# A change to a kernel

A Trainium2 kernel in Tile. Each change is traced through the code before it is run; then its result is given, and at the end why.

## The inputs

From the reference program:

~~~python
D_MODEL = 1024
BATCH = 1
SEQ = 1024
DEPTH = 1
GRID_W = 64
CTX_LEN = 256
N_MIXERS = 2
N_HY_LAYERS = (DEPTH + N_MIXERS - 1) // N_MIXERS
N_ML_LAYERS = DEPTH // N_MIXERS
EPS = 1e-6
SHORT_W = 3
HY_EMB_BANDS = 16
HY_EMB_DIM = 1 + 2 * HY_EMB_BANDS
HY_FILTER_WIDTH = 64
HY_MAX_DECAY = math.log(1e-2) / 0.3
HY_MIN_DECAY = math.log(1e-2) / 1.5
ML_INNER = 2 * D_MODEL
ML_HEADS = 4
ML_HEAD_DIM = ML_INNER // ML_HEADS
ML_QKV_BLOCK = 4
ML_N_BLOCKS = ML_INNER // ML_QKV_BLOCK
ML_CHUNK = 128
ML_NORM_EPS = 1e-5
FFN_HIDDEN = 2816
kernel_name = 'hyena_mlstm_prefix_dit'
~~~

## The kernel

This version passes the check below. Parts that the changes do not touch are left out, as marked.

~~~python
import math
from contextlib import ExitStack
import numpy as np
import concourse.bass as bass
import concourse.tile as tile
from concourse import mybir
from concourse._compat import with_exitstack
F32 = mybir.dt.float32
F32R = mybir.dt.float32r
AF = mybir.ActivationFunctionType
ALU = mybir.AluOpType
PSUM = bass.MemoryType.PSUM
DRAM = bass.MemoryType.DRAM
L = 1024
D = 1024
NF = 2048
FH = 2816
NHT = FH // 128
KT = D // 128
# ... lines 20 to 34 left out
    ("ks0", 4.5, 5.625, 7.875), ("mod4", 3.75, 4.875, 6.375), ("switch", 7, 7, 7),
    ("za0", 7.875, 8.125, 8.125), ("ks1", 7.5, 11.75, 17.125), ("zb0", 9, 13.125, 16.75),
    ("za1", 16, 16.125, 17.25), ("mod3", 17.625, 17.625, 18.75), ("zb1", 17.625, 19.625, 21.875),
    ("ga0", 17.875, 20, 22.375), ("ga1", 22.875, 22.875, 22.875),
]
class Kern:
    def __init__(self, ctx, tc, a):
        self.ctx, self.tc, self.nc, self.a = ctx, tc, tc.nc, a
    def pool(self, name, **kw):
        return self.ctx.enter_context(self.tc.tile_pool(name=name, **kw))
    def mm3(self, out, lh, ll, rh, rl, start, stop):
        mm = self.nc.tensor.matmul
        mm(out=out, lhsT=lh, rhs=rh, start=start, stop=False)
        mm(out=out, lhsT=lh, rhs=rl, start=False, stop=False)
        mm(out=out, lhsT=ll, rhs=rh, start=False, stop=stop)
    def split(self, hi, lo, src):
# ... lines 51 to 57 stand in the diff
        self.wp = self.pool("wp", bufs=2)
# ... lines 59 to 64 stand in the diff
        with ExitStack() as s1:
            self.fp = s1.enter_context(tc.tile_pool(name="fp", bufs=2))
            s2 = s1.enter_context(ExitStack())
            self.sp = s2.enter_context(tc.tile_pool(name="sp", bufs=1))
            self.filter_loads()
            self.more_consts()
            self.first_loads()
# ... lines 72 to 75 left out
            self.wsplit(1)
            self.hT, self.q = {}, {}
            with tc.high_priority():
                self.first_norm(0)
            self.wsplit(2)
# ... lines 81 to 84 left out
            self.pads = [self.xtile(i, [128, L + 2], f"pad{i}") for i in range(2)]
            for p in self.pads:
                nc.vector.memset(p[:, 0:1], 0.0)
                nc.vector.memset(p[:, L + 1:L + 2], 0.0)
            self.main = self.main_gen()
            self.weave(s1, s2)
            self.qsplit(0, 4, 8)
            for cp in range(2, 4):
                self.opmm(0, 0, cp)
                self.qsplit(1, 4 * cp - 8, 4 * cp - 4)
# ... lines 95 to 101 stand in the diff
    def weave(self, s1, s2):
        def switch():
            s2.close()
            self.np_ = s1.enter_context(self.tc.tile_pool(name="np", bufs=1))
            yield 1
        nk, ns, nb = (16 + OFF[k][-1] for k in "ksb")
        na, ng = (8 + OFF[k][-1] for k in "ag")
        make = {
            "kern0": (nk, lambda: self.kern0), "mod2": (8, lambda: self.mod_gen(2, (6, 7))),
            "kern1": (nk, lambda: self.kern_gen(1)), "ks0": (ns, lambda: self.kspec_gen(0)),
            "mod4": (8, lambda: self.mod_gen(4, (7,))), "switch": (1, switch),
            "za0": (na, lambda: self.zfft_a(0)), "ks1": (ns, lambda: self.kspec_gen(1)),
            "zb0": (nb, lambda: self.zfft_b(0)), "za1": (na, lambda: self.zfft_a(1)),
            "mod3": (8, lambda: self.mod_gen(3, (2, 3))), "zb1": (nb, lambda: self.zfft_b(1)),
# ... lines 116 to 118 left out
        for i, (name, t0, tm, t1) in enumerate(PLAN):
            n = make[name][0]
            for k in range(n):
                f = 2 * (k + 1) / n
                ev.append((t0 + (tm - t0) * f if f < 1 else tm + (t1 - tm) * (f - 1), i, k, name))
        ev.sort()
        gens, m = {}, 0
        for t, _, k, name in ev:
            while m < 26 and m < t - 1e-9:
                next(self.main)
# ... lines 129 to 131 left out
            next(gens[name])
        for _ in self.main:
            pass
        for g in gens.values():
            assert next(g, None) is None
    def consts(self):
# ... lines 138 to 141 left out
        self.scl = cp.tile([128, KT], F32, name="scl")
        nc.scalar.activation(out=self.scl, in_=self.cvec, func=AF.Silu)
        self.mshift = {ch: cp.tile([128, KT], F32, name=f"mod{ch}") for ch in (0, 1, 3, 4)}
        self.invn = cp.tile([128, KT], F32, name="invn")
        dr = self.dr
        self.dk = dr.tile([16, 128, D], F32, name="dk")
        self.kd = dr.tile([16, 128, D], F32, name="kd")
# ... lines 149 to 154 stand in the diff
        eng.dma_start(out=t, in_=self.a[name])
        return t
    def more_consts(self):
        nc, a, cp = self.nc, self.a, self.cp
        self.ident = self.vec("eye", [128, 128], nc.scalar)
        self.modb = self.vec("mod_b", [128, 6, KT], nc.scalar)
        self.ng = self.vec("norm_g", [128, 2, KT], nc.scalar)
# ... lines 162 to 164 left out
        self.cw = self.vec("ffn_conv_w", [128, NHT, 9], nc.gpsimd)
        self.cb = self.vec("ffn_conv_b", [128, NHT], nc.gpsimd)
    def htile(self, k, th, hl, name, dt=F32R):
        return self.hp.tile([128, 512], dt, tag=f"h{hl}{k}_{th}", name=name)
    def ftile(self, tag, name, dt=F32, bufs=3):
        if tag in ("h", "l"):
            bufs = 4
        return self.fp.tile([128, 512], dt, tag=tag, name=name, bufs=bufs)
    def rp(self, name):
        return self.fp.tile([128, D], F32, tag="rp", name=name, bufs=4)
    def filter_loads(self):
        nc, a, sp = self.nc, self.a, self.sp
        fw = self.fp.tile([128, 512], F32, tag="az", name="fw", bufs=1)
        nc.vector.memset(fw, 0.0)
        self.fw = [fw[0:66 if i == 0 else 128, 128 * i:128 * i + 128] for i in range(3)]
        pos = self.rp("pos")
# ... lines 181 to 186 left out
        for i, n in ((1, "hy_f_w2"), (2, "hy_f_w3")):
            for h in range(2):
                pr = slice(64 * h, 64 * h + 64)
                nc.gpsimd.dma_start(out=self.fw[i][pr, pr], in_=a[n])
    def filter_late(self):
# ... lines 192 to 194 left out
        self.split(self.woh, self.wol, self.wo)
# ... lines 196 to 203 left out
    def filter_mlp(self):
# ... lines 205 to 215 left out
        nc.vector.tensor_scalar(out=fb, in0=fv[:, 0:3], scalar1=fv[:, 3:4], scalar2=None, op0=ALU.mult)
        cur = [self.pos[hf][0:66] for hf in range(2)]
        for ly, w in enumerate(self.fw):
            for hf in range(2):
                p = self.bank("ax", f"mlp{hf}{ly}")
                nc.tensor.matmul(out=p, lhsT=w, rhs=cur[hf], start=True, stop=True)
                pre = self.rp(f"pre{hf}{ly}")[:, 0:512]
                nc.scalar.activation(out=pre, in_=p, func=AF.Identity, scale=fv[:, 3:4], bias=fb[:, ly:ly + 1])
                n = self.ftile("o", f"n{hf}{ly}")
                nc.vector.tensor_scalar(out=n, in0=pre, scalar1=1.0 / (2 * math.pi), scalar2=MAGIC, op0=ALU.mult, op1=ALU.add)
                nc.vector.tensor_scalar(out=n, in0=n, scalar1=MAGIC, scalar2=None, op0=ALU.subtract)
                for c in (C1, C2):
                    nc.vector.scalar_tensor_tensor(out=pre, in0=n, scalar=-c, in1=pre, op0=ALU.mult, op1=ALU.add)
                nc.vector.tensor_scalar(out=pre, in0=pre, scalar1=PI_LO, scalar2=-PI_LO, op0=ALU.min, op1=ALU.max)
                h = self.ftile("t1", f"hs{hf}{ly}", bufs=2)
                nc.scalar.activation(out=h, in_=pre, func=AF.Sin)
                cur[hf] = h
        for hf in range(2):
            hv = cur[hf].rearrange("p (n i s) -> p n i s", n=8, i=16)
            for g in range(2):
                pr = slice(64 * g, 64 * g + 64)
                o = 64 * g + 32 * hf
                dh = self.s_h[pr, :, o:o + 32].rearrange("p i (n s) -> p n i s", n=8)
                dl = self.s_l[pr, :, o:o + 32].rearrange("p i (n s) -> p n i s", n=8)
                nc.scalar.activation(out=dh, in_=hv[pr], func=AF.Copy)
                nc.vector.tensor_tensor(out=dl, in0=hv[pr], in1=dh.bitcast(F32), op=ALU.subtract)
    def mod_gen(self, ch, tags):
        nc, a = self.nc, self.a
        acc = self.rp(f"macc{ch}") if self.fp else self.op.tile([128, D], F32, tag="macc", name=f"macc{ch}")
        for kt in range(KT):
            w = self.op.tile([128, D], F32, tag="junk", name=f"mw{ch}_{kt}") if ch == 5 else self.xtile(tags[kt % len(tags)], [128, D], f"mw{ch}_{kt}")
            nc.sync.dma_start(out=w, in_=a["mod_w"][kt * 128:kt * 128 + 128, ch * D:ch * D + D])
            if kt == 0:
                nc.vector.tensor_scalar(out=acc, in0=w, scalar1=self.scl[:, 0:1], scalar2=None, op0=ALU.mult)
            else:
                nc.vector.scalar_tensor_tensor(out=acc, in0=w, scalar=self.scl[:, kt:kt + 1], in1=acc, op0=ALU.mult, op1=ALU.add)
            if kt == KT - 1:
                if ch in (3, 4):
                    p = self.bank("ax", f"mv{ch}")
                    for j in range(KT):
                        nc.tensor.matmul(out=p[:, j:j + 1], lhsT=acc[:, j * 128:j * 128 + 128], rhs=self.ones[:, 0:1], start=True, stop=True)
                    self.mod_fin(ch, p)
                else:
                    self.mod_row(ch, acc)
            yield 1
    def mod_fin(self, ch, p):
        nc = self.nc
        t = self.mshift[ch]
        nc.vector.tensor_tensor(out=t, in0=p[:, 0:KT], in1=self.modb[:, ch], op=ALU.add)
        if ch in (1, 4):
            nc.vector.scalar_tensor_tensor(out=t, in0=t, scalar=1.0, in1=self.ng[:, ch // 4], op0=ALU.add, op1=ALU.mult)
    def mod_row(self, ch, acc):
        nc = self.nc
        b = self.rp(f"mrow{ch}") if self.fp else self.op.tile([128, D], F32, tag="junk", name=f"mrow{ch}")
        nc.sync.dma_start(out=b[0:1], in_=self.a["mod_b_row"][:, ch * D:ch * D + D])
        nc.vector.tensor_tensor(out=acc[0:1], in0=acc[0:1], in1=b[0:1], op=ALU.add)
        for h in range(2):
            hs = slice(h * 512, h * 512 + 512)
            p = self.bank("ax", f"mr{ch}{h}")
            nc.tensor.matmul(out=p, lhsT=self.ones, rhs=acc[:, hs], start=True, stop=True)
            if ch == 5:
                nc.scalar.activation(out=self.g2[:, hs], in_=p, func=AF.Copy)
                continue
            o = self.ftile("o", f"mro{ch}{h}")
            nc.scalar.activation(out=o, in_=p, func=AF.Copy)
            nc.sync.dma_start(out=self.dg[0][:, hs], in_=o)
    def mods_start(self, ch, dv):
        nc = self.nc
        ps = [self.bank("mm", f"ms{ch}{h}") for h in range(2)]
        acc = [self.ftile("hl"[h], f"msa{ch}{h}") for h in range(2)]
        pe = [kt for kt in range(KT) if kt not in dv]
        def fold():
            for h in range(2):
                nc.vector.tensor_tensor(out=acc[h][0:1], in0=ps[h][0:1], in1=acc[h][0:1], op=ALU.add)
        for kt in range(KT):
            if kt == dv[-1] > pe[-1]:
                fold()
            for h in range(2):
                wv = self.msw[ch, kt, h]
                if kt == dv[0]:
                    nc.vector.tensor_scalar(out=acc[h], in0=wv, scalar1=self.scl[:, kt:kt + 1], scalar2=None, op0=ALU.mult)
                elif kt in dv:
                    nc.vector.scalar_tensor_tensor(out=acc[h], in0=wv, scalar=self.scl[:, kt:kt + 1], in1=acc[h], op0=ALU.mult, op1=ALU.add)
                else:
                    nc.tensor.matmul(out=ps[h][0:1], lhsT=self.scl[:, kt:kt + 1], rhs=wv, start=kt == pe[0], stop=kt == pe[-1])
        if pe[-1] > dv[-1]:
            fold()
        p = self.bank("ax", f"mv{ch}")
        for h in range(2):
            for j in range(4):
                js = slice(j * 128, j * 128 + 128)
                nc.tensor.matmul(out=p[:, h * 4 + j:h * 4 + j + 1], lhsT=acc[h][:, js], rhs=self.ones[:, 0:1], start=True, stop=True)
        self.mod_fin(ch, p)
    def rstd(self, ss, n, name):
        nc, cp = self.nc, self.cp
        v = cp.tile([128, n], F32, tag="rs_v", name=name + "v", bufs=2)
        nc.vector.tensor_scalar(out=v, in0=ss, scalar1=1.0 / D, scalar2=EPS, op0=ALU.mult, op1=ALU.add)
        r = cp.tile([128, n], F32, tag="rs_r", name=name + "r", bufs=2)
        nc.scalar.activation(out=r, in_=v, func=AF.Sqrt)
        nc.vector.reciprocal(out=r, in_=r)
        t = cp.tile([128, n], F32, tag="rs_t", name=name + "t", bufs=2)
        nc.vector.tensor_tensor(out=t, in0=r, in1=r, op=ALU.mult)
        nc.vector.tensor_tensor(out=t, in0=t, in1=v, op=ALU.mult)
        nc.vector.tensor_scalar(out=t, in0=t, scalar1=-0.5, scalar2=1.5, op0=ALU.mult, op1=ALU.add)
        nc.vector.tensor_tensor(out=r, in0=r, in1=t, op=ALU.mult)
        return r
    def norm_pre(self, xs, junk, name, mid=None):
        nc, cp = self.nc, self.cp
        ss = cp.tile([128, len(xs)], F32, tag="ss", name=name + "ss", bufs=2)
        for j, (x, _) in enumerate(xs):
            nc.scalar.activation(out=junk(), in_=x, func=AF.Square, accum_out=ss[:, j:j + 1])
        if mid:
            mid()
        r = self.rstd(ss, len(xs), name)
        for j, (x, xn) in enumerate(xs):
            if x is xn and int(name[2]) * 4 + j in XA:
                nc.scalar.activation(out=xn, in_=x, func=AF.Copy, scale=r[:, j:j + 1])
                continue
            nc.vector.tensor_scalar(out=xn, in0=x, scalar1=r[:, j:j + 1], scalar2=None, op0=ALU.mult)
    def norm_T(self, xs, g, sh, dst, tmpf, name):
        nc = self.nc
        for kt in range(KT):
            p = self.bank("ax", f"{name}p{kt}")
            for j, (_, xn) in enumerate(xs):
                nc.tensor.transpose(out=p[:, j * 128:j * 128 + 128], in_=xn[:, kt * 128:kt * 128 + 128], identity=self.ident)
            t = tmpf(f"{name}t{kt}")
            if kt % 2 == 0:
# ... lines 343 to 350 stand in the diff
        for t in range(8):
            xt = self.xtile(t, [128, D], f"xin{t}")
            self.xin.append(xt)
        self.msw = {}
        n = 0
        for step in ORDER:
            if step[0] == "w":
# ... lines 358 to 361 left out
            else:
                _, ch, k0, k1 = step
                for kt in range(k0, k1):
                    for h in range(2):
                        w = self.htile(n // 4, n % 4 // 2, "hl"[n % 2], f"mw{ch}_{kt}{h}", F32)
                        n += 1
                        c0 = ch * D + h * 512
                        nc.sync.dma_start(out=w, in_=a["mod_w"][kt * 128:kt * 128 + 128, c0:c0 + 512])
                        self.msw[ch, kt, h] = w
# ... lines 371 to 373 left out
    def first_pre(self, th):
        self.norm_pre([(x, x) for x in self.xin[th * 4:th * 4 + 4]], lambda: self.sp.tile([128, D], F32, tag="kacc", name="junk"), f"n1{th}")
    def first_norm(self, th):
        nc, a = self.nc, self.a
        xt = self.xin[th * 4:th * 4 + 4]
        def dst(kt):
            h = self.htile(kt, th, "h", f"hTh{kt}_{th}")
            l = self.htile(kt, th, "l", f"hTl{kt}_{th}")
            self.hT[kt, th] = (h, l)
            return h, l
        self.norm_T([(x, x) for x in xt], self.mshift[1], self.mshift[0], dst,
                    lambda n: self.rp(n)[:, 0:512], f"n1{th}")
# ... lines 386 to 395 left out
    def kern_gen(self, hf):
# ... lines 397 to 399 left out
        acc = self.kacc
        def s0(it, d):
# ... lines 402 to 407 left out
        def s1(it, d):
# ... lines 409 to 418 left out
            if i == 0:
# ... lines 420 to 425 left out
                pc = self.bank("ax", f"pc{hf}")
# ... lines 427 to 435 left out
        def m2(it, d):
            i, hf = it
            d["p2"] = p2 = self.bank("ax", f"ka{i}{hf}")
            self.mm3(p2, self.akh, self.akl, *d["hl"], True, True)
        def s3(it, d):
            i, hf = it
            o = self.ftile("o", f"ko{i}{hf}")
            nc.scalar.activation(out=o, in_=d["p2"], func=AF.Copy)
            nc.sync.dma_start(out=self.dk[:, i * 8:i * 8 + 8, hf * 512:hf * 512 + 512], in_=o)
        yield from self.pipe(list(zip(OFF["k"], (s0, s1, s2, m2, s3))), [(i, hf) for i in range(15, -1, -1)])
    def bmat(self, name, k2):
        b = self.fp.tile([128, 256], F32R, tag="bm", name=f"{name}{k2}", bufs=4)
        self.nc.gpsimd.dma_start(out=b, in_=self.a[name][k2])
        return b[:, 0:128], b[:, 128:256]
    def kspec_gen(self, hf):
        nc = self.nc
        cs = slice(hf * 512, hf * 512 + 512)
        pair = {}
        def ld(k2, d):
            if k2 % 2 == 0:
                pair[k2] = pair[k2 + 1] = r = self.rp(f"kr{k2}{hf}").rearrange("p (k c) -> p k c", k=2)
# ... lines 457 to 459 left out
        def s1(k2, d):
            h = self.ftile("h", f"krh{k2}{hf}", F32R)
            l = self.ftile("l", f"krl{k2}{hf}", F32R)
            self.split(h, l, pair[k2][:, k2 % 2])
            d["hl"] = h, l
        def m1(k2, d):
            d["p"] = p = self.bank("ax", f"ks{k2}{hf}")
            self.mm3(p, *d["bm"], *d["hl"], True, True)
        def s2(k2, d):
            o = self.ftile("o", f"kso{k2}{hf}")
            nc.scalar.activation(out=o, in_=d["p"], func=AF.Copy)
            nc.sync.dma_start(out=self.kd[k2, :, cs], in_=o)
        yield from self.pipe(list(zip(OFF["s"], (ld, lb, s1, m1, s2))), range(16))
    def wplan(self):
        a = self.a
        seq = []
        for ct in range(8):
            seq += [(f"in{8 + ct}", a["hy_w_in"][8 + ct], None), (f"in{16 + ct}", a["hy_w_in"][16 + ct], None)]
# ... lines 478 to 486 stand in the diff
        while len(self.wraw) < min(n, len(self.wseq)):
            name, src, cp = self.wseq[len(self.wraw)]
            raw = self.wp.tile([128, D], F32, tag="raw", name="wr" + name, bufs=2)
            nc.sync.dma_start(out=raw if cp is None else raw.rearrange("p (a b) -> p a b", a=2), in_=src)
            self.wraw.append(raw)
    def wsplit(self, n):
        nc = self.nc
        while len(self.wspl) < min(n, len(self.wseq)):
            i = len(self.wspl)
            self.wload(i + 1)
            name, _, cp = self.wseq[i]
            raw = self.wraw[i]
            if name in self.late:
                i = self.late[name]
                hl = tuple([self.htile(2 * i + b, 0, hl, f"w{hl}{name}{b}") for b in range(2)] for hl in "hl")
                for b in range(2):
                    self.split(hl[0][b], hl[1][b], raw[:, b * 512:b * 512 + 512])
                self.wspl.append(hl)
                continue
            h = self.wp.tile([128, D], F32R, tag="wh", name="wh" + name, bufs=2)
            l = self.wp.tile([128, D], F32R, tag="wl", name="wl" + name, bufs=2)
            if cp is None:
                self.split(h, l, raw)
            else:
                for b in range(2):
                    bs = slice(b * 512, b * 512 + 512)
                    sc = self.invn[:, 2 * cp + b:2 * cp + b + 1]
                    nc.scalar.activation(out=h[:, bs], in_=raw[:, bs], func=AF.Copy, scale=sc)
                    nc.vector.scalar_tensor_tensor(out=l[:, bs], in0=raw[:, bs], scalar=sc, in1=h[:, bs].bitcast(F32), op0=ALU.mult, op1=ALU.subtract)
            self.wspl.append((h, l))
    def wnext(self, name):
        i = self.wi
        self.wi += 1
        assert self.wseq[i][0] == name, (self.wseq[i][0], name)
        self.wsplit(i + 1)
        self.wload(i + 3)
        self.wsplit(i + 2)
        return self.wspl[i]
    def proj(self, name, tags=("mm", "mm")):
        return self.projs([name], tags)[0]
    def projs(self, names, tags=("mm", "mm")):
        w = [self.wnext(n) for n in names]
        ps = [[self.bank(tags[h], f"{n}p{h}") for h in range(2)] for n in names]
        for h in range(2):
            for kt in range(KT):
                ks = slice(kt * 128, kt * 128 + 128)
                rh, rl = self.hT[kt, h]
                for p, (wh, wl) in zip(ps, w):
                    self.mm3(p[h], wh[:, ks], wl[:, ks], rh, rl, kt == 0, kt == KT - 1)
        return ps
    def inproj(self, ct, out, ps=None):
        nc = self.nc
        ps = ps or self.proj(f"in{ct}")
        pad = self.pads[self.npad % 2]
# ... lines 541 to 548 left out
    def main_gen(self):
# ... lines 550 to 552 left out
        for ct in range(8):
            ps = self.projs([f"in{8 + ct}", f"in{16 + ct}"]) if ct == 0 else (None, None)
            x1 = self.xtile(2, [128, L], f"x1_{ct}")
# ... lines 556 to 579 left out
    def zfft_a(self, hf):
# ... lines 581 to 583 left out
        def s0(q, d):
# ... lines 585 to 672 left out
    def gate_gen(self, hf):
# ... lines 674 to 678 left out
        def s0(ip, d):
# ... lines 680 to 701 left out
        def s3(ip, d):
            pt = d["pt"]
            if hf == 1:
                if ip == 0:
                    self.y1 = [self.np_.tile([128, L], F32, tag=f"z{c}", name=f"y1_{c}") for c in range(4)]
                for c in range(4):
                    yv = self.y1[c].rearrange("p (n i r) -> p n i r", n=16, i=8)[:, :, ip]
                    nc.scalar.activation(out=yv, in_=pt[:, c * 128:c * 128 + 128].rearrange("p (r n) -> p n r", n=16), func=AF.Copy)
                return
            for c in range(4):
                xv = self.x0[hf * 4 + c].rearrange("p (n i r) -> p n i r", n=16, i=8)[:, :, ip]
                nc.vector.tensor_tensor(out=xv, in0=pt[:, c * 128:c * 128 + 128].rearrange("p (r n) -> p n r", n=16), in1=xv, op=ALU.mult)
        yield from self.pipe(list(zip(OFF["g"], (s0, s1, m1, s2, m2, s3))), range(8))
    def qsplit(self, th, c0, c1):
        nc, q = self.nc, self.q
        ts = slice(th * 512, th * 512 + 512)
        for ct in range(c0, c1):
            x = self.x0[ct][:, ts]
            if ct >= 4:
                nc.vector.tensor_tensor(out=x, in0=x, in1=self.y1[ct - 4][:, ts], op=ALU.mult)
            h = self.htile(ct, th, "h", f"qh{ct}_{th}")
            l = self.htile(ct, th, "l", f"ql{ct}_{th}")
            self.split(h, l, x)
            q[ct, th] = (h, l)
    def opmm(self, th, dh, cp):
        if cp == 0:
            self.ops = [self.bank("mm" if dh == 0 else "ax", f"op{th}{dh}{j}") for j in range(4)]
        wh, wl = self.wnext(f"o{th}{dh}{cp}")
        for b in range(2):
            ct = 2 * cp + b
            bs = slice(b * 512, b * 512 + 512)
            qh, ql = self.q[ct, th]
            for j in range(4):
                js = slice(j * 128, j * 128 + 128)
                self.mm3(self.ops[j], qh[:, js], ql[:, js], wh[:, bs], wl[:, bs], ct == 0, ct == KT - 1)
    def outproj(self):
        nc, a, op = self.nc, self.a, self.op
        g1 = op.tile([128, D], F32, tag="bc0", name="g1")
        nc.sync.dma_start(out=g1, in_=self.dg[0])
        g1b = op.tile([128, D], F32, tag="bc1", name="g1b")
# ... lines 742 to 748 stand in the diff
                t = th * 4 + j
                nc.sync.dma_start(out=x1[j], in_=a["x"][t * 128:t * 128 + 128])
                nc.vector.tensor_tensor(out=x1[j], in0=x1[j], in1=g1b, op=ALU.add)
            def evac(j, dh):
                ds = slice(dh * 512, dh * 512 + 512)
                t = op.tile([128, 512], F32, tag="ot", name=f"ot{th}{dh}{j}", bufs=2)
                nc.vector.tensor_tensor(out=t, in0=ps[j], in1=g1[:, ds], op=ALU.mult)
                nc.vector.tensor_tensor(out=x1[j][:, ds], in0=x1[j][:, ds], in1=t, op=ALU.add)
# ... lines 757 to 759 left out
                    load(cp)
            ps = self.ops
            for cp in range(4):
                self.opmm(th, 1, cp)
                if th == 0:
                    load(cp)
                evac(cp, 0)
# ... lines 767 to 824 stand in the diff
            th, kt = divmod(len(self.uspl), NHT)
            ur = self.op.tile([128, 512], F32, tag="nt", name=f"ur{th}{kt}", bufs=2)
            nc.sync.dma_start(out=ur, in_=self.du[kt, :, th * 512:th * 512 + 512])
            h = self.htile(kt % 8, 1, "h", f"uh{th}{kt}")
# ... lines 829 to 842 stand in the diff
                js = slice(j * 128, j * 128 + 128)
                for dh in dhs:
                    for kt, uh, ul, wh, wl in kts:
# ... lines 846 to 851 stand in the diff
                self.usplit(th * NHT + kt + 3)
                uh, ul = self.uspl[th * NHT + kt]
                group.append((kt, uh, ul, wh, wl))
                if (th and kt == 0) or kt >= NHT - LAST:
                    continue
                if kt == 0:
                    for dh in (1, 0):
# ... lines 859 to 864 left out
            if th == 0:
                self.wsplit(self.wi + 2)
            for j in range(4):
                mms(j, group)
                self.finish(th, j, ps[j], g2, fg)
    late = {}
    def finish(self, th, j, ps, g2, fg):
        nc, op = self.nc, self.op
        n = f"{th}{j}"
        t = th * 4 + j
        y = op.tile([128, D], F32, tag=f"xn{j % 2}", name="y" + n)
        ss = op.tile([128, 2], F32, tag="ss2", name="ssf" + n, bufs=2)
        jk = op.tile([128, D], F32, tag="junk", name="jk" + n)
        halves = [slice(0, 512), slice(512, 1024)]
        last = th == 1 and j >= 2
        yf = y
        if last and j == 3:
            yf = op.tile([128, D], F32, tag="macc", name="yf")
        for dh, ds in enumerate(halves):
            nc.vector.tensor_tensor(out=y[:, ds], in0=ps[dh], in1=g2[:, ds], op=ALU.mult)
            nc.vector.tensor_tensor(out=y[:, ds], in0=y[:, ds], in1=self.x1[t][:, ds], op=ALU.add)
            nc.scalar.activation(out=jk[:, ds], in_=y[:, ds], func=AF.Square, accum_out=ss[:, dh:dh + 1])
            if last:
                nc.vector.tensor_tensor(out=yf[:, ds], in0=y[:, ds], in1=fg[:, ds], op=ALU.mult)
        s1 = op.tile([128, 1], F32, tag="ss1", name="sst" + n, bufs=2)
        nc.vector.tensor_tensor(out=s1, in0=ss[:, 0:1], in1=ss[:, 1:2], op=ALU.add)
        r = self.rstd(s1, 1, "rf" + n)
        o = op.tile([128, D], F32, tag=f"xn{2 + j % 2}", name="of" + n)
        dst = self.a["out"][t * 128:t * 128 + 128]
        if last:
            for dh, ds in enumerate(halves):
                if j == 3 and dh == 0:
                    nc.vector.tensor_scalar(out=o[:, ds], in0=yf[:, ds], scalar1=r, scalar2=None, op0=ALU.mult)
                else:
                    nc.scalar.activation(out=o[:, ds], in_=yf[:, ds], func=AF.Copy, scale=r)
                nc.sync.dma_start(out=dst[:, ds], in_=o[:, ds])
        else:
            nc.vector.scalar_tensor_tensor(out=o, in0=y, scalar=r, in1=fg, op0=ALU.mult, op1=ALU.mult)
            nc.sync.dma_start(out=dst, in_=o)
# ... lines 904 to 909 left out
def _hilo(x):
    hi = _r12(x)
    lo = _r12(x - hi)
    return hi.astype(np.float32), lo.astype(np.float32)
def _constants():
    p = np.arange(128)
    n2, n1s = p // 4, p % 4
    A = np.zeros((128, 128))
# ... lines 918 to 929 left out
    B = np.zeros((16, 128, 128))
    Bi = np.zeros((16, 128, 128))
    for k2 in range(1, 16):
        th = 2 * np.pi * ((n1[:, None] * (k2 + 32 * k1)[None, :]) % NF) / NF
# ... lines 934 to 944 left out
    th = 2 * np.pi * ((n1[:, None] * k[None, :]) % NF) / NF
# ... lines 946 to 978 left out
    time = 4 * i[None, :] + n1s[:, None] + 64 * n2[:, None]
    tt = np.where(time < L, time, NF - time)
# ... lines 981 to 985 left out
    bh, bl = _hilo(B)
# ... lines 987 to 1046 left out
~~~

## The check

Each version is built for the chip and then run in the instruction-level simulator with its race detector on. The run must end, and the outputs must be finite and agree with the reference within bounds. A version can fail by a data race, a semaphore race, a deadlock, NaN or inf, wrong values, a read of memory that it has not written, or a refusal by the build. The simulator fills memory that was never written with NaN and refuses most reads of bytes that still belong to an earlier tile. Tile gives a tile its slot at its first write; tiles of one tag take their slots in the order in which the code first writes them, while other ready work may be reordered; a deadlock over slots is found when the kernel is built.

## Change 1, to the kernel above

~~~diff
--- before.py
+++ after.py
@@ -51,7 +51,8 @@
         self.nc.scalar.activation(out=hi, in_=src, func=AF.Copy)
         self.nc.vector.tensor_tensor(out=lo, in0=src, in1=hi.bitcast(F32), op=ALU.subtract)
     def bank(self, tag, name):
-        return self.ps.tile([128, 512], F32, tag=tag, name=name, bufs=4)
+        pool = self.ps if tag == "mm" else self.pa
+        return pool.tile([128, 512], F32, tag=tag, name=name, bufs=4)
     def run(self):
         nc, a, tc = self.nc, self.a, self.tc
         self.cp = self.pool("cp", bufs=1)
@@ -59,6 +60,8 @@
         self.hp = self.pool("hp", bufs=1)
         self.xp = self.pool("xp", bufs=1)
         self.ps = self.pool("ps", bufs=4, space=PSUM)
+        self.pas = self.ctx.enter_context(ExitStack())
+        self.pa = self.pas.enter_context(self.tc.tile_pool(name="pa", bufs=4, space=PSUM))
         self.dr = self.pool("dr", bufs=1, space=DRAM)
         self.consts()
         self.wplan()
@@ -95,7 +98,11 @@
         self.fp = None
         self.op = self.pool("op", bufs=1)
         self.outproj()
-        self.ffn_up()
+        with ExitStack() as s:
+            self.pas.close()
+            self.pc = s.enter_context(tc.tile_pool(name="pc", bufs=2, space=PSUM))
+            self.ffn_up()
+        self.pa = self.pool("pa2", bufs=4, space=PSUM)
         self.ffn_down()
     def xtile(self, i, shape, name):
         return self.xp.tile(shape, F32, tag=f"x{i}", name=name)
@@ -149,6 +156,7 @@
         self.dz = [dr.tile([16, 128, 512], F32, name=f"dz{h}") for h in range(2)]
         self.dd = [dr.tile([16, 128, 512], F32, name=f"dd{h}") for h in range(2)]
         self.du = dr.tile([NHT, 128, L], F32, name="du")
+        self.dx = dr.tile([8, 128, D], F32, name="dx")
         self.dg = [dr.tile([128, D], F32, name=f"dg{i}") for i in range(2)]
     def vec(self, name, shape, eng):
         t = self.cp.tile(shape, F32, name="v_" + name)
@@ -343,8 +351,9 @@
                 nc.scalar.activation(out=t, in_=p, func=AF.Identity, scale=g[:, kt:kt + 1], bias=sh[:, kt:kt + 1])
             else:
                 nc.vector.tensor_scalar(out=t, in0=p, scalar1=g[:, kt:kt + 1], scalar2=sh[:, kt:kt + 1], op0=ALU.mult, op1=ALU.add)
-            h, l = dst(kt)
-            self.split(h, l, t)
+            hl = dst(kt)
+            if hl:
+                self.split(*hl, t)
     def first_loads(self):
         nc, a = self.nc, self.a
         self.xin = []
@@ -478,9 +487,6 @@
         seq += [(f"in{ct}", a["hy_w_in"][ct], None) for ct in range(8)]
         wo = a["hy_w_out"].rearrange("(j a p) d -> j p a d", a=2, p=128)
         seq += [(f"o{th}{dh}{cp}", wo[cp][:, :, dh * 512:dh * 512 + 512], cp) for th in range(2) for dh in range(2) for cp in range(4)]
-        for t in range(NHT):
-            seq += [(f"ug{t}", a["ffn_w_up"][NHT + t], None), (f"ua{t}", a["ffn_w_up"][t], None)]
-        seq += [(f"d{th}{kt}", a["ffn_w_down"][kt * 128:kt * 128 + 128], None) for th in range(2) for kt in range(NHT)]
         self.wseq, self.wraw, self.wspl, self.wi, self.uspl = seq, [], [], 0, []
     def wload(self, n):
         nc = self.nc
@@ -742,7 +748,6 @@
         nc.sync.dma_start(out=g1b, in_=a["hy_b_out"].broadcast_to([128, D]))
         nc.vector.tensor_tensor(out=g1b, in0=g1b, in1=g1, op=ALU.mult)
         self.x1 = [self.xtile(t, [128, D], f"x1o_{t}") for t in range(8)]
-        h2T = {}
         for th in range(2):
             x1 = self.x1[th * 4:th * 4 + 4]
             def load(j):
@@ -767,58 +772,150 @@
             ps = self.ops
             for j in range(4):
                 evac(j, 1)
-            def dst(kt):
-                if th == 0:
-                    h = op.tile([128, 512], F32R, tag=f"h2h{kt}", name=f"h2h{kt}_0")
-                    l = op.tile([128, 512], F32R, tag=f"h2l{kt}", name=f"h2l{kt}_0")
-                else:
-                    h = self.htile(kt, 0, "h", f"h2h{kt}_1")
-                    l = self.htile(kt, 0, "l", f"h2l{kt}_1")
-                h2T[kt, th] = (h, l)
-                return h, l
+            for j in range(4):
+                nc.sync.dma_start(out=self.dx[th * 4 + j], in_=x1[j])
             xn = [op.tile([128, D], F32, tag=f"xn{j}", name=f"xn{th}{j}") for j in range(4)]
             xs = [(x1[j], xn[j]) for j in range(4)]
-            self.norm_pre(xs, lambda: op.tile([128, D], F32, tag="junk", name="junk2"), f"n2{th}",
-                          (lambda: self.wsplit(self.wi + 2)) if th else None)
-            self.norm_T(xs, self.mshift[4], self.mshift[3], dst,
-                        lambda n: op.tile([128, 512], F32, tag="nt", name=n, bufs=2), f"n2{th}")
-        self.hT = h2T
+            self.norm_pre(xs, lambda: op.tile([128, D], F32, tag="junk", name="junk2"), f"n2{th}")
+            if th == 0:
+                self.braw = [self.xtile(j, [128, 2, 512], f"braw{j}") for j in range(4)]
+                self.B = {}
+            else:
+                t = [op.tile([128, 2, 512], F32, tag=f"bc{j}", name=f"b12_{j}") for j in range(2)]
+                self.b12 = [t[j // 2][:, j % 2] for j in range(4)]
+            self.norm_T(xs, self.mshift[4], self.mshift[3], self.b0 if th == 0 else self.b1, self.braw0 if th == 0 else self.braw1, f"n2{th}")
+    def braw0(self, name):
+        kt = int(name[-1])
+        return self.braw[kt % 4][:, kt // 4]
+    def braw1(self, name):
+        kt = int(name[-1])
+        if kt < 4:
+            return self.b12[kt]
+        self.b22 = self.op.tile([128, 512], F32, tag="nt", name=name, bufs=2)
+        return self.b22
+    def b0(self, kt):
+        h, l = (self.op.tile([128, 512], F32R, tag=f"h2{x}{kt}", name=f"b{x}{kt}") for x in "hl")
+        self.B[("11", "21")[kt // 4], kt % 4] = (h, l)
+        return h, l
+    def b1(self, kt):
+        nc, j = self.nc, kt % 4
+        r, b12 = self.braw[j], self.b12[j]
+        def put(which, out, in0, in1, k, th):
+            nc.vector.tensor_tensor(out=out, in0=in0, in1=in1, op=ALU.subtract)
+            h, l = (self.htile(k, th, x, f"t{which}{x}{j}") for x in "hl")
+            self.split(h, l, out)
+            self.B[f"T{which}", j] = (h, l)
+        if kt < 4:
+            put(1, r[:, 0], b12, r[:, 0], j, 0)
+            return None
+        hl = self.xp.tile([128, 2, 512], F32R, tag=f"x{kt}", name=f"b22hl{j}")
+        self.B["22", j] = (hl[:, 0], hl[:, 1])
+        self.split(hl[:, 0], hl[:, 1], self.b22)
+        put(2, r[:, 0], self.b22, r[:, 0], 4 + j, 0)
+        put(3, b12, self.b22, b12, j, 1)
+        put(4, r[:, 1], r[:, 1], r[:, 0], 4 + j, 1)
+        return None
+    def up_load(self, b):
+        if b >= NHT:
+            return
+        raws = []
+        for n, i in (("g", NHT + b), ("a", b)):
+            r = self.wp.tile([128, D], F32, tag="raw", name=f"wru{n}{b}", bufs=2)
+            self.nc.sync.dma_start(out=r, in_=self.a["ffn_w_up"][i])
+            raws.append(r)
+        self.upraw[b] = raws
+    def up_prep(self, b):
+        nc, op = self.nc, self.op
+        if b >= NHT:
+            return
+        self.up_load(b)
+        g, a = self.upraw.pop(b)
+        lo, hi = slice(0, 512), slice(512, 1024)
+        A = {}
+        def hl(which, h, l, src, eng):
+            nc.scalar.activation(out=h, in_=src, func=AF.Copy)
+            eng.tensor_tensor(out=l, in0=src, in1=h.bitcast(F32), op=ALU.subtract)
+            for i, w in enumerate(which):
+                A[w] = h[:, i * 512:i * 512 + 512], l[:, i * 512:i * 512 + 512]
+        gh = self.wp.tile([128, D], F32R, tag="wh", name=f"gh{b}", bufs=2)
+        gl = self.wp.tile([128, D], F32R, tag="wl", name=f"gl{b}", bufs=2)
+        hl(("A11", "A12"), gh, gl, g, nc.vector)
+        s12 = self.xtile(2, [128, D], f"s12_{b}")
+        s43 = self.xtile(3, [128, D], f"s43_{b}")
+        tt = nc.gpsimd.tensor_tensor
+        tt(out=s12[:, lo], in0=a[:, lo], in1=a[:, hi], op=ALU.add)
+        tt(out=s12[:, hi], in0=s12[:, lo], in1=g[:, lo], op=ALU.subtract)
+        tt(out=s43[:, hi], in0=g[:, lo], in1=a[:, lo], op=ALU.subtract)
+        tt(out=s43[:, lo], in0=g[:, hi], in1=s12[:, hi], op=ALU.subtract)
+        h, l = (op.tile([128, D], F32R, tag=f"xn{i}", name=f"s12{x}{b}") for i, x in enumerate("hl"))
+        hl(("S1", "S2"), h, l, s12, nc.vector)
+        h, l = (op.tile([128, D], F32R, tag=f"xn{2 + i}", name=f"s43{x}{b}") for i, x in enumerate("hl"))
+        hl(("S4", "S3"), h, l, s43, nc.gpsimd)
+        h, l = (op.tile([128, 512], F32R, tag=t, name=f"a22{x}{b}", bufs=2) for t, x in (("ot", "h"), ("nt", "l")))
+        hl(("A22",), h, l, a[:, hi], nc.gpsimd)
+        self.A[b] = A
+    def up_mm(self, b, out, wa, wb, start, stop):
+        ah, al = self.A[b][wa]
+        for j in range(4):
+            js = slice(j * 128, j * 128 + 128)
+            bh, bl = self.B[wb, j]
+            self.mm3(out, ah[:, js], al[:, js], bh, bl, start and j == 0, stop and j == 3)
     def ffn_up(self):
-        nc, a, op = self.nc, self.a, self.op
+        nc, op = self.nc, self.op
         pads = [op.tile([128, 18, 66], F32, name=f"fpad{i}", tag=f"fpad{i}") for i in range(2)]
         for p in pads:
             nc.gpsimd.memset(p, 0.0)
-        self.g2 = op.tile([128, D], F32, tag="bc0", name="g2")
-        mods = self.mod_gen(5, None)
-        for t in range(NHT):
-            next(mods, None)
-            if t == NHT - 1:
-                self.usplit(2)
-            if t == 0:
-                g, aa = self.projs(["ug0", "ua0"])
-            else:
-                g = self.proj(f"ug{t}")
-            pad = pads[t % 2]
-            acc = op.tile([128, L], F32, tag=f"xn{t % 2}", name=f"facc{t}")
-            for h in range(2):
-                nc.scalar.activation(out=pad[:, 1 + 8 * h:9 + 8 * h, 1:65], in_=g[h].rearrange("p (r c) -> p r c", r=8), func=AF.Copy)
-            for h in range(2):
-                nc.scalar.activation(out=acc[:, h * 512:h * 512 + 512], in_=g[h], func=AF.Identity, scale=self.cw[:, t, 4:5], bias=self.cb[:, t:t + 1])
-            if t:
-                aa = self.proj(f"ua{t}", ("mm", "mm") if t == NHT - 1 else ("ax", "ax"))
-            av = acc.rearrange("p (r c) -> p r c", r=16)
-            for dy in range(3):
-                for dx in range(3):
-                    if dy == 1 and dx == 1:
+        self.upraw, self.A = {}, {}
+        s0, tail = {}, {}
+        self.up_prep(0)
+        for b in range(NHT + 1):
+            if b < NHT:
+                self.up_prep(b + 1)
+                if b == NHT - 1:
+                    self.down_plan()
+                    self.wsplit(self.wi + 2)
+                    self.usplit(2)
+                s0[b] = self.bank("mm", f"s0_{b}")
+                self.up_mm(b, s0[b], "A11", "11", True, True)
+                x = self.bank("mm", f"ux{b}")
+                nc.scalar.activation(out=x, in_=s0[b], func=AF.Copy)
+            if b:
+                self.up_mm(b - 1, s0[b - 1], "A22", "T4", False, True)
+                tail.pop(b - 1)()
+            if b == NHT:
+                break
+            pad = pads[b % 2]
+            pv = pad[:, 1:17, 1:65]
+            z = self.bank("mm", f"uz{b}")
+            pu = op.tile([128, 2, 512], F32, tag="junk", name=f"pu{b}")
+            p5, u2 = pu[:, 0], pu[:, 1]
+            at = op.tile([128, D], F32, tag="macc", name=f"at{b}") if b % 2 else self.xtile(1, [128, D], f"at{b}")
+            self.up_mm(b, z, "S1", "T1", True, True)
+            nc.scalar.activation(out=p5, in_=z, func=AF.Copy)
+            self.up_mm(b, s0[b], "S2", "T2", False, True)
+            nc.scalar.activation(out=u2, in_=s0[b], func=AF.Copy)
+            self.up_mm(b, x, "A12", "21", False, True)
+            nc.scalar.activation(out=pad[:, 1:9, 1:65], in_=x.rearrange("p (r c) -> p r c", r=8), func=AF.Copy)
+            self.up_mm(b, z, "S4", "22", False, True)
+            nc.vector.tensor_tensor(out=pad[:, 9:17, 1:65], in0=z.rearrange("p (r c) -> p r c", r=8), in1=u2.rearrange("p (r c) -> p r c", r=8), op=ALU.add)
+            self.up_mm(b, s0[b], "S3", "T3", False, True)
+            nc.vector.tensor_tensor(out=at[:, 512:1024], in0=s0[b], in1=p5, op=ALU.add)
+            def finish(b=b, pad=pad, pv=pv, at=at):
+                nc.scalar.activation(out=at[:, 0:512], in_=s0.pop(b), func=AF.Copy)
+                acc = self.pc.tile([128, L], F32, tag="acc", name=f"facc{b}", bufs=2)
+                av = acc.rearrange("p (r c) -> p r c", r=16)
+                nc.scalar.activation(out=av, in_=pv, func=AF.Identity, scale=self.cw[:, b, 4:5], bias=self.cb[:, b:b + 1])
+                for i in range(9):
+                    if i == 4:
                         continue
-                    i = dy * 3 + dx
-                    nc.vector.scalar_tensor_tensor(out=av, in0=pad[:, dy:dy + 16, dx:dx + 64], scalar=self.cw[:, t, i:i + 1], in1=av, op0=ALU.mult, op1=ALU.add)
-            s = op.tile([128, L], F32, tag=f"xn{2 + t % 2}", name=f"fs{t}")
-            nc.scalar.activation(out=s, in_=acc, func=AF.Silu)
-            for h in range(2):
-                hs = slice(h * 512, h * 512 + 512)
-                nc.vector.tensor_tensor(out=s[:, hs], in0=aa[h], in1=s[:, hs], op=ALU.mult)
-            nc.sync.dma_start(out=self.du[t], in_=s)
+                    dy, dx = divmod(i, 3)
+                    nc.vector.scalar_tensor_tensor(out=av, in0=pad[:, dy:dy + 16, dx:dx + 64], scalar=self.cw[:, b, i:i + 1], in1=av, op0=ALU.mult, op1=ALU.add)
+                s = self.xtile(0, [128, L], f"fs{b}")
+                nc.scalar.activation(out=s, in_=acc, func=AF.Silu)
+                nc.vector.tensor_tensor(out=s, in0=at, in1=s, op=ALU.mult)
+                nc.sync.dma_start(out=self.du[b], in_=s)
+                self.A.pop(b)
+            tail[b] = finish
     def usplit(self, n):
         nc = self.nc
         while len(self.uspl) < min(n, 2 * NHT):
@@ -829,14 +926,20 @@
             l = self.htile(kt % 8, 1, "l", f"ul{th}{kt}")
             self.split(h, l, ur)
             self.uspl.append((h, l))
+    def down_plan(self):
+        a = self.a
+        LAST = 4
+        for i in range(2 * LAST):
+            self.late[f"d{i // LAST}{NHT - LAST + i % LAST}"] = i % LAST
+        self.wseq += [(f"d{th}{kt}", a["ffn_w_down"][kt * 128:kt * 128 + 128], None) for th in range(2) for kt in range(NHT)]
     def ffn_down(self):
         nc, a, op = self.nc, self.a, self.op
-        g2 = self.g2
+        g2 = self.g2 = op.tile([128, D], F32, tag="bc0", name="g2")
+        mods = self.mod_gen(5, None)
+        self.x1 = [self.xtile(t, [128, D], f"x1r_{t}") for t in range(8)]
         fg = op.tile([128, D], F32, tag="bc1", name="fg")
         nc.sync.dma_start(out=fg, in_=a["final_g"].broadcast_to([128, D]))
         LAST = 4
-        for i in range(2 * LAST):
-            self.late[f"d{i // LAST}{NHT - LAST + i % LAST}"] = i % LAST
         for th in range(2):
             ps = [[self.bank("mm" if dh == 0 else "ax", f"dn{th}{j}{dh}") for dh in range(2)] for j in range(4)]
             def mms(j, kts, dhs=(0, 1)):
@@ -846,6 +949,11 @@
                         self.mm3(ps[j][dh], uh[:, js], ul[:, js], wh[dh], wl[dh], kt == 0, kt == NHT - 1)
             group = []
             for kt in range(NHT):
+                if th == 0 and kt >= 2:
+                    next(mods, None)
+                if 10 <= kt < 14:
+                    t = th * 4 + kt - 10
+                    nc.sync.dma_start(out=self.x1[t], in_=self.dx[t])
                 wh, wl = self.wnext(f"d{th}{kt}")
                 if not isinstance(wh, list):
                     wh, wl = ([w[:, dh * 512:dh * 512 + 512] for dh in range(2)] for w in (wh, wl))
~~~

### Trace

1. Hunks in order.
- `bank`: tag "mm" comes from `self.ps`, anything else from `self.pa`, 4 bufs each.
- `run`: pool `pa` in its own ExitStack `pas`; around `ffn_up`, `pas` closes, `pc` (PSUM, `bufs=2`) opens and closes, then `pa2` opens.
- `consts`: DRAM tile `dx` [8,128,D].
- `norm_T`: `dst` may return None.
- `wplan`: up and down weights removed from `wseq`.
- `outproj`: x1 stored to `dx`; the second norm now feeds `b0`/`b1`, a Strassen-Winograd operand set in `self.B`.
- `up_load`, `up_prep`, `up_mm`, `ffn_up`: new seven-product up projection with PSUM banks `s0`, `ux`, `uz` and `acc` in `pc`.
- `down_plan`, `ffn_down`: weight list appended late, chunk 5 of mod and x1 reloads moved here.

2. PSUM space. There are 8 banks of 2 KiB per partition. `ps` holds tag "mm" with 4 banks and `pa` tag "ax" (and any other non-mm tag) with 4. `pc` has tag "acc", [128,1024] F32 = 4 KiB, 2 bufs = 4 banks, opened after `pas.close()`. 4+4 = 8, and `pa2` takes 4 after `pc` closes. Stack order: `pas` was entered on `ctx` after `ps`; `dr` (DRAM), `fp`, `np`, `op` opened after it. Does closing `pa` while later pools are open break a stack? Within PSUM `pa` is the last pool; `dr` and `op` lie in other memories. The passing code closes `s2` with `sp` under `s1` and opens `np` in its place. The space question closes by memory. At exit, `pas` is already empty, so nothing closes twice.

3. Algebra. up = A·B in 2×2 blocks: rows g (A1*) and a (A2*), contraction halves lo/hi, columns th. B keys: `b0` gives "11" for kt 0-3 (K lo, th 0) and "21" for kt 4-7; B12 (kept raw as `b12`, not a key) and "22" are the same for th 1.
S1 = a_lo+a_hi = A21+A22. S2 = S1−A11. S3 (`s43[:, hi]`) = g_lo−a_lo = A11−A21. S4 (`lo`) = A12−S2.
`put(1)`: T1 = B12−B11. `put(2)`: T2 = B22−T1 where `r[:, 0]` now holds T1. `put(3)`: T3 = B22−B12. `put(4)`: `r[:,1]−r[:,0]` = B21−T2; Winograd's T4 is T2−B21, so T4 is negated and A22·T4 adds.
Products: s0=P1=A11B11; x copies P1; z=S1T1=P5; s0+=S2T2 gives U2=P1+P6; x+=A12B21 gives C11; z+=S4B22 gives P5+P3; pad rows 9-16 = z+u2 = P1+P6+P5+P3 = C12. s0+=S3T3 gives U3=U2+P7; at hi = s0+p5 = U3+P5 = C22. s0+=A22·(B21−T2) = U3−P4 = C21, into at lo. The order matters: at hi is read before the A22 product. Algebra holds, and g rows go to pad, a rows to at.

4. The layout of `hy`-style weights: `ffn_w_up[i]` is [128, D] with column block ks of kt, as `projs` used `wh[:, ks]` for kt. lo covers kt 0-3, hi kt 4-7. In `up_mm`, `ah[:, js]` with j 0-3 pairs with B[wb, j]. Consistent.

5. The `has_written` question for `x`. `x = self.bank("mm", f"ux{b}")` is written by ScalarE with `nc.scalar.activation(out=x, in_=s0[b], func=AF.Copy)`, then the matmuls `self.up_mm(b, x, "A12", "21", False, True)` run with `start=False`. The Trainium skill on PSUM states that ScalarE writes neither set nor clear the bits: a matmul without the first flag accumulates where the bit is set and overwrites where clear. So does every element of that bank carry a set bit? The bank of `x` is one of four "mm" banks, last used by full [128,512] accumulations. A `start` matmul over [128,512] clears and then sets all bits of its output, so after any full-width matmul all 512 columns × 4 quadrants are set. What used each bank last?

6. Users of the "mm" banks. `mods_start` writes `ps[h][0:1]` with start over partition 0 only: quadrant 0, all columns 512, bits set again. `opmm` for dh 0 takes all four "mm" banks with [128,512] outputs, twice (th 0 and 1), the second just before `ffn_up`. After that, all four banks have all bits set. In `ffn_up` each s0 and z writes full width, and `x` gets full-width accumulations. No narrower start falls between. So bits are set on every bank and the add lands on P1. Between two tiles of one bank the bits persist, as the skill states nothing resets them but TensorE. The seed is safe on every rotation, since the "mm" tag owns its four banks for the whole run.

7. Rotation of "mm" slots: 3 tiles per block (s0, ux, uz), 4 bufs. First writes: b=0: s0_0, ux0, uz0; b=1: s0_1, ux1, uz1. Slots: s0_0→0, ux0→1, uz0→2, s0_1→3. ux1 needs a free slot: ux0 released after pad rows 1-8 copy, the uz0 after the pad add. s0_0 is freed after `tail` (copy to at lo). Code order in b=1: s0_1 written, ux1 written (copy from s0_1), then A22 into s0_0, tail(0). ux1 takes slot 1 (ux0 done earlier in program order). uz1 comes after tail(0); slots 2 or 0 free. Each freed by earlier instructions only. No cycle.
At the end b=22: only A22 of b=21 and the tail. Fine.

8. Same-bank engine access: ScalarE reads s0 bank and writes x bank; tile tracking orders each. DVE `pad[:, 9:17]` with in0 `z` PSUM and in1 `u2` SBUF: one PSUM input. `at` add: s0 PSUM, p5 SBUF: one. Taps: `in1=av` in PSUM `acc` with in0 pad in SBUF: one PSUM input and PSUM output of 4-byte dtype. `av` spans two banks; ScalarE and VectorE accesses with 1024 columns crossing banks: the skill says trn2 can read multiple PSUM banks with a single instruction, and measured steps running into the next bank. `Silu` reads `acc` from PSUM into SBUF. No matmul targets it. GpSimd: `s12`, `s43`, a22 operands all in SBUF. `tt` names `in0=a[:, lo]` with `a` a wp tile. Legal.

9. GpSimd `eng.tensor_tensor(out=l, in0=src, in1=h.bitcast(F32))` writes F32R output; the DVE form already writes F32R in `split`. Is an F32R output refused on Pool? The skill does not say; the op is elementwise fp32 and the dtype is a 4-byte one.
Pool's cross-core hazard: `tt` chains use the same partitions per core, so none, and tile adds waits.

10. Matmul operand types: B tiles F32R from `htile`, `op.tile(... F32R)`, and "22" from `self.xp.tile([128, 2, 512], F32R, tag=f"x{kt}")`, kt 4-7. A tiles: F32R all. `mm3` first operand hi rounded by Copy into F32R. T tags: T1 `htile(j,0)`, T2 `htile(4+j,0)`, T3 `htile(j,1)`, T4 `htile(4+j,1)`. `put` is called `put(3, b12, ..., j, 1)` and T4 `4+j, 1`: distinct, all 16 tags used.

11. Do these clash with other live tiles of `hp`? q tiles sit in h/l {ct}_{th}. In th=1 `b1` writes `htile(j,0)`: q[.,0] was read in th 0, and q[.,1] by opmm(1,...), issued before. Slot waits on earlier reads. Then `usplit` uses `htile(kt % 8, 1)` (T3/T4 tags), and `late` weights use `htile(2*i+b, 0)` (T1/T2). `usplit(2)` at b = NHT−1 = 21: it first-writes tiles u0_0 and u0_1 in tags h0_1 and h1_1, which are T3 j=0 and j=1, still to be read by S3·T3 of block 21 later in code. The call stands in `if b == NHT - 1:` before `self.up_mm(b, s0[b], "S3", "T3", False, True)`.

12. Test that as a deadlock or stale read. `self.B["T3", 0]` = htile(0,1) h and l, tags `hh0_1`, `hl0_1`, one buffer (`hp` bufs=1). `usplit(2)`: `len(self.uspl) < min(2, 44)`, kt = 0,1; `h = self.htile(kt % 8, 1, "h", ...)` → tags hh0_1, hh1_1. The split writes happen at code position before block 21's S2 T2, S3 T3. T3 j=0 has later readers in program order: block 21's `self.up_mm(b, s0[b], "S3", "T3", ...)` with `bh, bl = self.B["T3", 0]`. The new tile's first write must wait for the release of T3, which depends on all accessors, including the later matmuls.

13. Is that a cycle? ScalarE runs in order on its queue, but Tile's scheduler may reorder other ready work. The u write is a ScalarE Copy that is blocked on the slot; the scheduler can go on with other ready instructions, and tiles of one tag keep order. For tag hh0_1: T3 h first, then u h. T3's release follows block 21's S3 product. That product needs s0[21], z and so on, none of which needs u0_0. The DMA read of `du` into `ur` tag "nt", bufs 2: `ur` takes "nt" slots. Tag "nt" order: a22l tiles per block (bufs 2), ur0, ur1. `ur0` is after a22l21 (up_prep(21) ran at b=20; up_prep(22) returns). ur0 takes the slot of a22l20, ur1 the slot of a22l21. a22l21 is read at the final A22 of block 21, which needs nothing from ur. No tag is first-written after ur by work that block 21 needs: "nt" no, and hh0_1 no. Junk, macc, x0, x1, "mm" are untouched by it. So the block is a wait, not a cycle, provided the scheduler does pass blocked instructions.

14. `wsplit(self.wi + 2)` at the same place: `self.wi` = 32 (16+8... = in 24 plus o 16 = 40); wseq entries d00, d01 appended by `down_plan`. `wload` raws take tag "raw" after wru21 pairs; bufs 2; `raw` d00 waits for g21 release (GpSimd, VectorE and ScalarE work of up_prep(21), already written). wh/wl: tags after gh21: bufs 2, wh of d00 takes gh20's slot, d01's takes gh21's, freed when A11/A12 of block 21 are read, later in code. Again only a forward wait; nothing block 21 needs follows on these tags. d00 is not in `late` (NHT−4=18).

15. Similar forward needs in steady state: at trip b, `up_prep(b+1)` runs before block b's products. Its tiles: gh (bufs 2) fine. But `s12`-hl use tags xn0, xn1 and xn2, xn3 from `op` with `bufs=1`: `op.tile([128, D], F32R, tag=f"xn{i}", name=f"s12{x}{b}")`. A new S1/S2 for b+1 must wait for block b's S1, S2 reads, written later in code. Block b needs nothing of xn(b+1). Next in the same way: hl for b+1 blocked on ScalarE, followed by block b work on ScalarE (`x` copy, p5). If the scheduler keeps strict order this would be a cycle; the stated rule is that other ready work may be reordered, with one tag's first writes held in order. a22 tiles (tags "ot", "nt", 2 bufs): a22 of b+1 needs a22 of b−1 released, read at `up_mm(b - 1, ..., "A22", ...)` later in trip b; forward again.
Cross-tag cycle check: block b needs A(b), s0/ux/uz slots, at, pu. `s12_`/`s43_` (x2, x3) of b+1 wait on b's splits, already written. raw of b+2 waits on prep(b+1). None of block b waits on prep(b+1). No cycle.

16. x tags in `ffn_up`: x0 `fs`, x1 `at` (even b), x2 s12, x3 s43, x4-7 B22. x0-3 were `braw`, last read in `b1`'s put; x4-7 in th=1 were x1 tiles 4-7: `self.xp.tile(... tag=f"x{kt}")` replaces x1o_{kt}, stored to `dx` and read by norm. And braw on x0-3 first written in norm_T(th=0) after x1[0-3] were stored: `load`, evac and norm of th 0 are done with them. Fine. But `self.x1` tiles 4-7 are first written in load at th=1 before. Fine.

17. b12 tags `bc0`, `bc1` replace g1, g1b after the last evac of th 1; [128,2,512] equals D. T1 needs b12; T3 written over b12. `braw1` for kt≥4 sets `self.b22` "nt". In `b1` for kt=4: j=0, `r[:,0]` is T1 of j 0. Right. B11 raw at `braw[kt%4][:, 0]` and B21 at `[:,1]`. The name ends in the digit kt. Right.

18. norm without `mid`: fine. `int(name[2])` unaffected. `norm_T` bank "ax" in `pa` at outproj: opened. `pas.close()` follows outproj, all earlier.

19. `at` read: `nc.vector.tensor_tensor(out=s, in0=at, in1=s, op=ALU.mult)` fully written lo and hi. pad: border memset; pad rows 1-16 written each trip. `finish` reads pad(b) in trip b+1 before pad(b+1) of other slot. `macc` for at odd, later `mod_gen(5)` acc. `junk` for `mw5`: fine; `jk` in finish after. `mods` in ffn_down: next at th 0 kt 2..21, 8 steps, kt=7's `mod_row` done at trip 9, calling `self.bank("ax", "mr5..")`. All "ax" banks: `ps` for th 0 takes 4 "ax" tiles `dn0j1` for dh 1. 

20. That is a candidate cycle. Order of first writes on tag "ax" of pa2: slots go at first write. In ffn_down, `mms` over kt=0 for `dh in (1, 0)` runs at kt 0 in th 0; whether it issues all j before trip 9 is in left-out lines 859-864, but for th=0 `(th and kt == 0)` is false, so kt=0 reaches `if kt == 0: for dh in (1, 0):`. So dn00..dn03 dh 1 are likely written at kt 0, taking all four "ax" slots until `finish(th, j...)` after the loop. mr50, in trip 9, then must wait for a release of a `dn0j1`. `mr5` evacuates to `g2`, `finish` reads `g2`: `nc.vector.tensor_tensor(out=y[:, ds], in0=ps[dh], in1=g2[:, ds], ...)`, and `dn0j1` is released only after that read of ps by finish, which needs g2, whose write needs mr5's bank. That is a cycle.

21. Does any line break it? `bank("ax")` resolves to `self.pa` = pa2, 4 bufs, 4 banks; "mm" is also filled by four `dn0j0`. All 8 PSUM banks hold down accumulators over trips 0 to 21. `mod_row` for ch 5 uses `p = self.bank("ax", f"mr{ch}{h}")` with no alternative. Could mr5 be first-written before the dn banks? Tag order follows code order: dn at kt 0, mr5 at trip 9. Step count: next at kt=2 is kt_mod 0, kt=9 is kt_mod 7, running `mod_row`. If the left-out lines fill only some dn banks at kt 0, dn banks must still be filled at the kt 1.. trips before the `LAST` part, since kts below 18 are accumulated in the loop; the group resets lie in lines 859-864. The previous version ran `mods` in `ffn_up`, where "ax" was free.

22. Could the unseen lines defer all dh 1 products past trip 9? The line `for dh in (1, 0):` at kt 0 issues dh 1 first for th=0, and u tiles recycle through 8 tags, so products of kt 0 and 1 must be issued before kt 9's `usplit` is consumed. Deferral is not available: `uspl` tags hold only 8.

23. Weighing. Algebra, the accumulation seed through set bits, PSUM space and the operand legality hold. The reallocation of mod row 5 into `ffn_down` while all "ax" slots hold the down accumulators makes mr50 wait for a release that itself needs `g2` from mr50. That is met at build when the slots are scheduled, on every schedule. Forecast: the build reports a deadlock over slots of tag "ax".

Verdict before the run: it deadlocks (chance of passing: 10 in 100).

### Result

The version deadlocked.

~~~text
DeadlockException: Deadlock detected!
Tile mr50_9658 (needed by I-9659, InstMatmult from kernel.py::283) is waiting for a slot of tag 'ax' of pool 'pa2' (bufs=4); all of that tag's slots are held by dn001_9303, dn011_9305, dn021_9307, dn031_9309.
Tile whd12_10270 (needed by I-10272, InstActivation from kernel.py::51) is waiting for a slot of tag 'wh' of pool 'wp' (bufs=2); all of that tag's slots are held by whd10_10046, whd11_10056.
Tile wrd14_10328 (needed by I-10329, InstDMACopy from kernel.py::496) is waiting for a slot of tag 'raw' of pool 'wp' (bufs=2); all of that tag's slots are held by wrd12_10260, wrd13_10268.
Tile dn100_10252 (needed by I-10280, InstMatmult from kernel.py::47) is waiting for a slot of tag 'mm' of pool 'ps' (bufs=4); all of that tag's slots are held by dn000_9302, dn010_9304, dn020_9306, dn030_9308.
Tile ur110_10550 (needed by I-10551, InstDMACopy from kernel.py::924) is waiting for a slot of tag 'nt' of pool 'op' (bufs=2); all of that tag's slots are held by ur18_10478, ur19_10514.
Tile uh18_10480 (needed by I-10482, InstActivation from kernel.py::51) is waiting for a slot of tag 'hh0_1' of pool 'hp' (bufs=1); all of that tag's slots are held by uh10_10040.
Tile uh19_10516 (needed by I-10518, InstActivation from kernel.py::51) is waiting for a slot of tag 'hh1_1' of pool 'hp' (bufs=1); all of that tag's slots are held by uh11_10052.
If the tiles on a line above must be live at the same time, raise bufs= for their tag or give some of them another tag.
  line 1151, in kernel: with tile.TileContext(nc) as tc:
~~~

## Trying a fix

Step 20 names the fault. `mr50` waits for an `ax` slot of `pa2`, whose four slots are held by `dn001` to `dn031`. Only `finish` releases those, and it needs `g2` from `mr50`. A repair must give row 5 its banks before the accumulators take theirs.

~~~diff
--- before.py
+++ after.py
@@ -936,5 +936,6 @@
         nc, a, op = self.nc, self.a, self.op
         g2 = self.g2 = op.tile([128, D], F32, tag="bc0", name="g2")
-        mods = self.mod_gen(5, None)
+        for _ in self.mod_gen(5, None):
+            pass
         self.x1 = [self.xtile(t, [128, D], f"x1r_{t}") for t in range(8)]
         fg = op.tile([128, D], F32, tag="bc1", name="fg")
@@ -950,6 +951,4 @@
             group = []
             for kt in range(NHT):
-                if th == 0 and kt >= 2:
-                    next(mods, None)
                 if 10 <= kt < 14:
                     t = th * 4 + kt - 10
~~~

`mr50` and `mr51` are now the first `ax` tiles of `pa2`, and their copies into `g2` free both slots without any `dn` tile. `junk` and `macc` wait only for `pu21` and `at21`, which block 21 finishes on its own. No tile or bank is added. The remaining risk is a fault that the deadlock hid: the PSUM seed of `ux`, the `acc` tiles over two banks, or the accuracy of the seven-product form. It looks moderate. Chance of passing: 83 in 100.

The patched version stopped with an error in the simulator.

~~~text
RuntimeError: I-6367: start=False matmul into ux0_6336 outside an open accumulation group in that PSUM bank (none started, already stopped, or the data belongs to another group): missing start=True?
~~~

### A second try, on top of the first

The first fault is gone: the build ends, and the simulator reaches one that the deadlock hid. `ux0_6336` is seeded by the ScalarE copy of `s0`, and `up_mm(b, x, "A12", "21", False, True)` then writes it with no group open in that bank. Full bits, on which steps 5 and 6 rest, do not satisfy this check. Counting on from 6336, one copy, three tiles, twelve matmuls, a copy, twelve matmuls and a copy put I-6367 at the first of those matmuls. The same slip stands at S2, S3, S4 and A22: each continues a group that `stop=True` had ended, which the message also names. A repair must open every group with `start=True` and move the sums to SBUF. Keeping groups open would leave reads of unfinished ones.

~~~diff
--- before.py
+++ after.py
@@ -879,7 +879,7 @@
                 self.up_mm(b, s0[b], "A11", "11", True, True)
                 x = self.bank("mm", f"ux{b}")
-                nc.scalar.activation(out=x, in_=s0[b], func=AF.Copy)
+                nc.scalar.activation(out=pads[b % 2][:, 1:9, 1:65], in_=s0[b].rearrange("p (r c) -> p r c", r=8), func=AF.Copy)
             if b:
-                self.up_mm(b - 1, s0[b - 1], "A22", "T4", False, True)
+                self.up_mm(b - 1, s0[b - 1], "A22", "T4", True, True)
                 tail.pop(b - 1)()
             if b == NHT:
@@ -893,14 +893,17 @@
             self.up_mm(b, z, "S1", "T1", True, True)
             nc.scalar.activation(out=p5, in_=z, func=AF.Copy)
-            self.up_mm(b, s0[b], "S2", "T2", False, True)
             nc.scalar.activation(out=u2, in_=s0[b], func=AF.Copy)
-            self.up_mm(b, x, "A12", "21", False, True)
-            nc.scalar.activation(out=pad[:, 1:9, 1:65], in_=x.rearrange("p (r c) -> p r c", r=8), func=AF.Copy)
-            self.up_mm(b, z, "S4", "22", False, True)
+            self.up_mm(b, s0[b], "S2", "T2", True, True)
+            nc.vector.tensor_tensor(out=u2, in0=s0[b], in1=u2, op=ALU.add)
+            self.up_mm(b, x, "A12", "21", True, True)
+            nc.vector.tensor_tensor(out=pad[:, 1:9, 1:65], in0=x.rearrange("p (r c) -> p r c", r=8), in1=pad[:, 1:9, 1:65], op=ALU.add)
+            self.up_mm(b, z, "S4", "22", True, True)
             nc.vector.tensor_tensor(out=pad[:, 9:17, 1:65], in0=z.rearrange("p (r c) -> p r c", r=8), in1=u2.rearrange("p (r c) -> p r c", r=8), op=ALU.add)
-            self.up_mm(b, s0[b], "S3", "T3", False, True)
-            nc.vector.tensor_tensor(out=at[:, 512:1024], in0=s0[b], in1=p5, op=ALU.add)
+            nc.vector.tensor_tensor(out=pad[:, 9:17, 1:65], in0=pad[:, 9:17, 1:65], in1=p5.rearrange("p (r c) -> p r c", r=8), op=ALU.add)
+            self.up_mm(b, s0[b], "S3", "T3", True, True)
+            nc.vector.tensor_tensor(out=at[:, 0:512], in0=s0[b], in1=u2, op=ALU.add)
+            nc.vector.tensor_tensor(out=at[:, 512:1024], in0=at[:, 0:512], in1=p5, op=ALU.add)
             def finish(b=b, pad=pad, pv=pv, at=at):
-                nc.scalar.activation(out=at[:, 0:512], in_=s0.pop(b), func=AF.Copy)
+                nc.vector.tensor_tensor(out=at[:, 0:512], in0=s0.pop(b), in1=at[:, 0:512], op=ALU.add)
                 acc = self.pc.tile([128, L], F32, tag="acc", name=f"facc{b}", bufs=2)
                 av = acc.rearrange("p (r c) -> p r c", r=16)
~~~

All seven products of a block are now complete groups, each read only after its stop, so no matmul continues a closed or missing group. P1 waits in the pad and in `u2`, and U3 in the low half of `at`, so no tile or bank is added. The pad of block b is free, because the tail of b−2 stands before its new first write. Left open are the `acc` tiles over two banks and the bounds on accuracy, neither of them reached yet. Chance of passing: 85 in 100.

The patched version passed the check.

The pass confirms both patches together; the patched version was not run on a chip. They cure both faults for the check. Row 5 now stands before the down projection in the code, no longer among its trips. The seven products stay, their sums now in SBUF.

"A repair must open every group with `start=True`" is too strong: no run tried a seed put through TensorE with groups left open. "A repair must give row 5 its banks before the accumulators take theirs" is too strong too: no run tried to free a bank by copying accumulators to SBUF before `g2` is needed.

## Why change 1 failed

The first rule comes from the message: a tile waits while all of its tag's slots are held, so if each of their releases needs the waiting tile's result, none ever comes. Before the change the generator ran in `ffn_up`, before the accumulators existed.

The second rule is the simulator's: as `mm3` calls it in this kernel, a `start=False` matmul needs an accumulation group that is open in its PSUM bank. A ScalarE write opens none. On trn2, the Trainium skill's page on PSUM says, such a matmul adds where the written-bit is set, so by steps 5 and 6 a chip would likely add onto the seed; the check still refuses it.

On a chip. The build stops while the instructions are being ordered, so no program exists and nothing reaches a chip.

The trace in hindsight. The forecast was right, for the right cause. Steps 20 and 21 decided it.

Step 20 rested partly on left-out lines for when the products of `kt` 0 are issued; the message settles that all four slots were held. Step 13's proviso that the scheduler passes blocked instructions is borne out, as the build stopped only in the down projection. Steps 11 to 15, no cycle in `ffn_up`, fit this too.

The trace missed a second fault, which the deadlock hid. Steps 5, 6 and 23 clear the seed of `ux` by the written-bits alone; the simulator also asks for an open group and refused it.

Step 9 left an F32R output on GpSimd open; the patched version keeps those lines and passes the check.

Three details are wrong, and none bears on the verdict. Step 14 first gives `self.wi` as 32, where its own sum of 24 and 16 gives 40. Step 10 counts 16 tags where `htile` has 16 pairs, an h and an l tag each, so 32 tags. Step 21 calls `ax` free in the old `ffn_up`, where the `ua` projections used it but gave its slots back each trip.

To carry over. When a generator that takes a PSUM bank is moved into another phase, count the slots of its tag already held there, and check whether their release needs the value that the generator produces. For each `start=False` matmul called as `mm3` calls it here, check also that the simulator finds a group open in its bank, not only that the written-bits are set.
